# A change to a kernel

A Trainium2 kernel in Tile. Each change is traced through the code before it is run; then its result is given, and at the end why.

## The inputs

From the reference program:

~~~python
D_MODEL = 1024
BATCH = 1
SEQ = 512
DEPTH = 1
CTX_LEN = 256
GRID_W = 64
CHUNK = 64
EPS = 1e-6
GLA_HEADS = 4
GLA_DK = 64
GLA_DV = 128
GLA_INNER = GLA_HEADS * GLA_DV
GLA_RANK = 16
GLA_GATE_NORM = 16.0
SSD_HEADS = 8
SSD_P = 64
SSD_N = 64
SSD_GROUPS = 2
SSD_INNER = SSD_HEADS * SSD_P
SSD_CONV_DIM = SSD_INNER + 2 * SSD_GROUPS * SSD_N
CONV_K = 3
D_MIX = GLA_INNER + SSD_INNER
D_FF = -(-8 * D_MODEL // (3 * 256)) * 256
PROJ_SIZES = (GLA_HEADS * GLA_DK, GLA_HEADS * GLA_DK, GLA_INNER, GLA_INNER, 2 * GLA_RANK,
              SSD_INNER, SSD_CONV_DIM, 2 * SSD_HEADS)
D_IN_PROJ = sum(PROJ_SIZES)
PROJ_SPLITS = tuple(int(s) for s in np.cumsum(PROJ_SIZES)[:-1])
DEPTH_2 = 2
N_BRANCH = 4
BRANCH_WIDTH = 256
HEAD_DIM = 64
N_HEADS = BRANCH_WIDTH // HEAD_DIM
MLA_Q_RANK = 256
MLA_KV_RANK = 128
MLA_NOPE_DIM = 64
MLA_ROPE_DIM = 32
MLA_V_DIM = BRANCH_WIDTH // N_HEADS
ROPE_BASE = 10000.0
CONV_CH = BRANCH_WIDTH
CONV_WIDTH = 31
FORGET_BIAS_INIT = 3.0
TOP_K = 2
def setup_inputs(seed=0):
    out = dict(first_inputs(seed))
    for name, value in second_inputs(seed + 1).items():
        if name != "x":
            out[name + "_2"] = value
    return out
def setup_inputs(seed=0):
    import zlib
    import numpy as np
    out = dict(_drawn_inputs(seed))
    spreads = {}
    factors = {'conv_b': 4.02,
     'gla_bg_f': 2.769,
     'gla_bg_b': 2.969,
     'b_gate_2': 8.0,
     'b_forget_2': 56.232,
     'mla_q_norm_2': 8.0,
     'mla_kv_norm_2': 8.0,
     'conv_b_2': 6.546,
     'conv_ln_g_2': 7.291,
     'conv_ln_b_2': 8.0,
     'b_router_group_2': 4.623,
     'b_router_expert_2': 6.121}
    for name, (base, spread) in spreads.items():
        noise = np.random.default_rng([zlib.crc32(name.encode()), seed]).standard_normal(out[name].shape)
        drawn = base * np.exp(spread * noise) if base else spread * noise
        out[name] = jnp.asarray(drawn.astype(out[name].dtype))
    for name, factor in factors.items():
        out[name] = (out[name] * factor).astype(out[name].dtype)
    return out
~~~

## The kernel

This version passes the check below. Parts that the changes do not touch are left out, as marked.

~~~python
from contextlib import ExitStack, nullcontext, nullcontext
import numpy as np
import concourse.bass as bass
import concourse.tile as tile
from concourse import mybir
F32 = mybir.dt.float32
F32R = mybir.dt.float32r
BF = mybir.dt.bfloat16
I32 = mybir.dt.int32
AF = mybir.ActivationFunctionType
OP = mybir.AluOpType
AX = mybir.AxisListType.X
PSUM = bass.MemoryType.PSUM
DRAM = bass.MemoryType.DRAM
D = 1024
T = 512
TC = 256
TA = T + TC
NEG = -1.0e30
FF = 2816
NFT = FF // 128
ORDER = (2, 0, 1, 3)
ALPHA = 4.0 ** 0.25
KEEP = {30, 31}
class Cols:
    def __init__(self):
        self.at = {}
        self.parts = []
        self.n = 0
    def add(self, name, a):
        a = np.ascontiguousarray(a)
        self.at[name] = self.n
        self.parts.append(a)
        self.n += a.shape[-1]
def per_part(v):
    return np.asarray(v).reshape(-1, 128).T
def kpack(w):
    k, n = w.shape
    return w.reshape(k // 128, 128, n).transpose(1, 0, 2)
def flat(parts):
    return np.concatenate([np.ascontiguousarray(p).reshape(-1) for p in parts])
def pack(i):
# ... lines 43 to 45 left out
    a["ctx"] = i["ctx"].reshape(TC, D)
    a["cT"] = np.ascontiguousarray(np.stack([per_part(i["c"][0]), per_part(i["c_ctx"])], axis=2))
    w = kpack(i["w_mod"][0]).reshape(128, 8, 24, 256).transpose(2, 0, 1, 3)
    a["wmod"] = np.ascontiguousarray(w).reshape(24, 128, 2048)
    wi = kpack(i["w_in"][0])
    q, k, v, r, lr, z, xbc, dt = np.split(wi, np.cumsum([256, 256, 512, 512, 32, 512, 768])[:7], axis=2)
    lrdt = np.concatenate([lr, dt], axis=2)
    units = [xbc[:, :, 0:256], xbc[:, :, 256:512], xbc[:, :, 512:768], lrdt, k, v[:, :, :256], v[:, :, 256:], q,
             r[:, :, :256], r[:, :, 256:], z[:, :, :256], z[:, :, 256:]]
# ... lines 55 to 61 left out
    wgt, wup = kpack(i["w_gate"][0]), kpack(i["w_up"][0])
    a["wff"] = flat([np.concatenate([wgt[:, :, 128 * f:128 * f + 128], wup[:, :, 128 * f:128 * f + 128]], axis=2)
                     for f in range(NFT)])
    wd = kpack(i["w_down"][0])
# ... lines 66 to 68 left out
    V = C1
# ... lines 70 to 72 left out
    cw = i["conv_w"][0].reshape(9, 768)
    V.add("convw", np.concatenate([per_part(cw[t]) for t in range(9)], axis=1))
    V.add("convb", per_part(i["conv_b"][0]))
    V.add("bgf", per_part(i["gla_bg_f"][0]))
# ... lines 77 to 79 left out
    V = C2
    for l in range(2):
        g = lambda n: i[n + "_2"][l]
        w = kpack(g("w_in"))
        cq, ckv, kr, sb, cv, fx, ff, gt = np.split(w, np.cumsum([256, 128, 32, 768, 512, 768, 4])[:7], axis=2)
        swp = lambda m: np.concatenate([m[..., 16:], m[..., :16]], axis=-1)
        units = [cq]
        units += [np.concatenate([cv[:, :, 128 * f:128 * f + 128], cv[:, :, 256 + 128 * f:384 + 128 * f]], axis=2) for f in range(2)]
        units += [np.concatenate([ckv, kr, swp(kr), ff], axis=2)]
        units += [x[:, :, 256 * n:256 * n + 256] for x in (sb, fx) for n in range(3)]
        a[f"win{l}"] = flat(units)
# ... lines 91 to 95 left out
        a[f"mla{l}"] = np.ascontiguousarray(np.concatenate(
            [np.concatenate([un, ur.reshape(128, 2, 128), swp(ur).reshape(128, 2, 128)], axis=2).reshape(128, 1024),
             uk[..., :64].reshape(128, 256), uk[..., 64:].reshape(128, 256)], axis=1)).reshape(-1)
        wb = [kpack(m) for m in g("w_branch")]
        a[f"wbr{l}"] = flat([wb[n][:, :, 512 * h:512 * h + 512] for n in ORDER for h in range(2)])
        wo = kpack(g("w_o"))
        a[f"wo{l}"] = flat([wo[:, :, 256 * c:256 * c + 256] for c in range(4)])
        a[f"wr{l}"] = np.ascontiguousarray(np.concatenate([kpack(g("w_router_group")), kpack(g("w_router_expert"))], axis=2))
        ge = np.concatenate([g("w_exp_gate").reshape(32, 8, 128, 256), g("w_exp_up").reshape(32, 8, 128, 256)], axis=3)
        a[f"weg{l}"] = np.ascontiguousarray(ge.transpose(0, 2, 1, 3)).reshape(32, 128, 4096)
        de = g("w_exp_down").reshape(32, 2, 128, 1024)
        a[f"wed{l}"] = np.ascontiguousarray(de.reshape(32, 2, 128, 2, 512).transpose(0, 2, 3, 1, 4)).reshape(32, 128, 2048)
        V.add(f"bgate{l}", per_part(g("b_gate")))
        V.add(f"cw{l}", np.concatenate([per_part(g("conv_w")[t]) for t in range(31)], axis=1))
        V.add(f"cb{l}", per_part(g("conv_b")))
        V.add(f"cg{l}", per_part(g("conv_ln_g")))
# ... lines 112 to 117 left out
    for n, c in enumerate((C0, C1, C2)):
        a[f"cst{n}"] = np.ascontiguousarray(np.concatenate(c.parts, axis=1))
    R = Cols()
    R.add("alog", np.concatenate([i["a_log_f"][0], i["a_log_b"][0]]))
# ... lines 122 to 126 left out
    for l in range(2):
        for n in ("ln1_g", "ln1_b", "ln2_g", "ln2_b"):
            R.add(f"{n}{l}", i[n + "_2"][l])
        R.add(f"br{l}", np.concatenate([i["b_router_group_2"][l], i["b_router_expert_2"][l]]))
    a["rows"] = np.concatenate(R.parts)
    return a, (C0, C1, C2), R
def consts():
# ... lines 134 to 148 left out
    C1.add("sel", s)
    C1.add("selb", np.repeat(s[:, :1], 128, axis=1))
    C1.add("hm", np.stack([(p < 64), (p >= 64)], axis=1).astype(f))
    C2.add("strict", np.where(r > c, 0, NEG).astype(f))
    C2.add("stri", (r < c).astype(f))
# ... lines 154 to 160 left out
class K:
    def __init__(self, tc, aps, out, C, R, dbg=None):
        self.tc, self.nc, self.i, self.out = tc, tc.nc, aps, out
        self.R, self.C, self.dbg = R, C, dbg
        self.ct = {}
        self.es = ExitStack()
        self.cst = self.es.enter_context(tc.tile_pool(name="cst", bufs=1))
        self.wraw = self.es.enter_context(tc.tile_pool(name="wraw", bufs=3))
        self.wsp = self.es.enter_context(tc.tile_pool(name="wsp", bufs=6))
        self.small = self.es.enter_context(tc.tile_pool(name="small", bufs=3))
        self.xp = self.es.enter_context(tc.tile_pool(name="xp", bufs=1, reuse_waits="tile"))
        self.consts(0, self.cst)
    def pair(self):
        return [self.xp.tile([128, 8, T], F32R, name=n) for n in ("xH", "xL")]
    def dump(self, name, ap):
        if self.dbg is not None and name in self.dbg:
            self.nc.gpsimd.dma_start(self.dbg[name], ap)
    def flat_ap(self, name, off, p, n):
        t = self.i[name]
        return bass.AP(tensor=t.tensor, offset=t.offset + off, ap=[[n, p], [1, n]])
    def load(self, name, off, n):
        R = self.wraw.tile([128, 2048], F32, name="R")
        self.last = self.nc.sync.dma_start(R[:, :n], self.flat_ap(name, off, 128, n))
        return R
    def row(self, name, off, n, p=128):
        t = self.i["rows"]
        return bass.AP(tensor=t.tensor, offset=t.offset + self.R.at[name] + off, ap=[[0, p], [1, n]])
    def consts(self, n, pool):
        t = pool.tile([128, self.C[n].n], F32, name=f"ct{n}")
        self.nc.gpsimd.dma_start(t, self.i[f"cst{n}"])
        for name, a in self.C[n].at.items():
            self.ct[name] = t, a
    def vec(self, name, c=0, n=1):
        t, a = self.ct[name]
        return t[:, a + c:a + c + n]
    def con(self, name, n=128):
        return self.vec(name, 0, n)
    def split(self, ap, n, lo=None):
        nc = self.nc
        H = self.wsp.tile([128, 512], F32R, name="H")
        L = self.wsp.tile([128, 512], F32R, name="L")
        nc.scalar.copy(H[:, :n], ap)
        (lo or nc.vector).tensor_sub(L[:, :n], ap, H[:, :n])
        return H, L
    def mm3(self, out, aH, aL, bH, bL, first, last):
        mm = self.nc.tensor.matmul
        mm(out, aH, bH, start=first, stop=False)
        mm(out, aH, bL, start=False, stop=False)
        mm(out, aL, bH, start=False, stop=last)
    def held(self, R, kt, w, WH, WL, lo=None):
        nc = self.nc
        hk = 512 // w
        v = R[:, :kt * w].rearrange("p (k w) -> p k w", w=w)
        for k0 in range(0, kt, hk):
            s = slice(k0, min(kt, k0 + hk))
            nc.scalar.copy(WH[:, s], v[:, s])
            (lo or nc.vector).tensor_sub(WL[:, s], v[:, s], WH[:, s])
        return [(WH[:, k], WL[:, k]) for k in range(kt)]
    def halves(self, R, kt, w, lo=None):
        v = R[:, :kt * w].rearrange("p (k w) -> p k w", w=w)
        hk = 512 // w
        res = []
        for k0 in range(0, kt, hk):
            k1 = min(kt, k0 + hk)
            H, L = self.split(R[:, k0 * w:k1 * w], (k1 - k0) * w, lo and lo[k0 // hk])
            Hv, Lv = (t[:, :(k1 - k0) * w].rearrange("p (k w) -> p k w", w=w) for t in (H, L))
            res += [(Hv[:, k - k0], Lv[:, k - k0]) for k in range(k0, k1)]
        return res
    def o1(self, R, kt, w, cts, toks, alloc, evac, lo=None):
        self.o1_s(self.halves(R, kt, w, lo), kt, cts, toks, alloc, evac)
    def o1_s(self, ks, kt, cts, toks, alloc, evac):
        for ci, (c0, m) in enumerate(cts):
            ps = alloc(ci)
            for k in range(kt):
                H, L = ks[k]
                for (xH, xL), t0, n, o in toks[ci] if isinstance(toks, dict) else toks:
                    self.mm3(ps[:m, o:o + n], H[:, c0:c0 + m], L[:, c0:c0 + m],
                             xH[:, k, t0:t0 + n], xL[:, k, t0:t0 + n], k == 0, k == kt - 1)
            evac(ci, ps)
    def o2a(self, R, kt, w, tts, alloc, evac, lo=None):
        self.o2a_s(self.halves(R, kt, w, lo), kt, tts, alloc, evac, 0, w)
    def o2a_s(self, ks, kt, tts, alloc, evac, c0, n):
        for (xH, xL), t, to in tts:
            ps = alloc(to)
            s = slice(t * 128, t * 128 + 128)
            for k in range(kt):
                H, L = ks[k]
                self.mm3(ps[:, :n], xH[:, k, s], xL[:, k, s], H[:, c0:c0 + n], L[:, c0:c0 + n], k == 0, k == kt - 1)
            evac(to, ps)
    def o2b(self, name, off, kts, xH, xL, kbase, alloc, evac):
# ... lines 251 to 253 left out
        for n in kts:
            R = self.load(name, off, n * 512)
# ... lines 256 to 264 left out
    def mul_res(self, ps, xH, xL, tt, ks, k0, nk):
        s = slice(tt * 128, tt * 128 + 128)
        for k, (H, L) in enumerate(ks, k0):
            self.mm3(ps, xH[:, k, s], xL[:, k, s], H, L, k == 0, k == nk - 1)
    def rsqrt1(self, y, v, w):
        nc = self.nc
        t = self.small.tile([128, 1], F32, name="rs_u")
        nc.vector.tensor_scalar(y.bitcast(I32), v.bitcast(I32), -0.5, 1597463007.0, op0=OP.mult, op1=OP.add)
        for _ in range(3):
            nc.vector.scalar_tensor_tensor(t, y, w, y, op0=OP.mult, op1=OP.mult)
            nc.vector.scalar_tensor_tensor(y, t, 1.5, y, op0=OP.add, op1=OP.mult)
    def rsqrt(self, y, v, n):
        nc = self.nc
        t = self.small.tile([128, 64], F32, name="rs_t")[:, :n]
        nc.vector.tensor_scalar(y.bitcast(I32), v.bitcast(I32), -0.5, 1597463007.0, op0=OP.mult, op1=OP.add)
        for _ in range(3):
            nc.vector.tensor_mul(t, y, y)
            nc.vector.scalar_tensor_tensor(t, t, -0.5, v, op0=OP.mult, op1=OP.mult)
            nc.vector.scalar_tensor_tensor(y, t, 1.5, y, op0=OP.add, op1=OP.mult)
class Mod:
    def __init__(self, k, bank):
        self.k, self.bank = k, bank
    def unit(self, u):
        k, nc = self.k, self.k.nc
        R = k.load("wmod", u * 128 * 2048, 2048)
        p = self.bank()
        Rv = R.rearrange("p (k w) -> p k w", w=256)
        for kt in range(8):
            g = kt % 4
            nc.tensor.matmul(p[32 * g:32 * g + 32, :256], k.SC[:, kt, :], Rv[:, kt, :], start=kt < 4, stop=kt >= 4)
        row = k.wsp.tile([128, 512], F32, name="row", tag="H")[:, :256]
        nc.scalar.copy(row, p[:, :256])
        return row
    def cols(self, us, between=None):
        k, nc = self.k, self.k.nc
        rows = []
# ... lines 301 to 312 left out
    def scale(self, c0, gain, name):
        k = self.k
        s = k.c1p.tile([128, 8, 2], F32, name=name)
        g = k.vec(gain, 0, 8)[:, :, None].to_broadcast([128, 8, 2])
        k.nc.vector.scalar_tensor_tensor(s, k.mT[:, c0:c0 + 8], 1.0, g, op0=OP.add, op1=OP.mult)
        return s
    def rowvec(self, u0, post, M, n0):
        k, nc = self.k, self.k.nc
        for n in (n0,):
            u = u0 + n
            nb = k.wsp.tile([128, 2, 256], F32, name="nb", tag="L")
# ... lines 324 to 331 left out
def block1_start(k):
    tc, nc = k.tc, k.nc
    V, A, G = nc.vector, nc.scalar, nc.gpsimd
# ... lines 335 to 337 left out
    cH = xtp.tile([128, 8, TC], F32R, name="cH")
    cL = xtp.tile([128, 8, TC], F32R, name="cL")
    with ExitStack() as es:
        P = lambda name, bufs, **kw: es.enter_context(tc.tile_pool(name=name, bufs=bufs, reuse_waits="tile", **kw))
# ... lines 342 to 344 left out
        cT = m1.tile([128, 8, 2], F32, name="cT")
        nc.sync.dma_start(cT, i["cT"])
        k.SC = k.c1p.tile([128, 8, 32], F32, name="SC")
        k.mT = k.c1p.tile([128, 48, 2], F32, name="mT")
        G.memset(k.SC, 0.0)
        A.activation(k.SC[:, :, 0:2], cT, AF.Silu)
        xin = [m1.tile([128, D], F32, name=f"xin{t}") for t in range(6)]
        junk = m1.tile([128, D], F32, name="junk")
        ss = m1.tile([128, 6], F32, name="ss")
        rst = m1.tile([128, 6], F32, name="rst")
        def tokens(n):
            ts = ((0, 1), (2, 3), (4, 5), ())[n]
            for t in ts:
                nc.sync.dma_start(xin[t], (i["x"] if t < 4 else i["ctx"])[128 * (t % 4):128 * (t % 4) + 128])
            for t in ts:
                A.activation(junk, xin[t], AF.Square, accum_out=ss[:, t:t + 1])
            if ts:
                c = slice(ts[0], ts[1] + 1)
                V.tensor_scalar(ss[:, c], ss[:, c], 1.0 / D, 1e-6, op0=OP.mult, op1=OP.add)
                k.rsqrt(rst[:, c], ss[:, c], 2)
                A.activation(xin[ts[0]], xin[ts[0]], AF.Copy, scale=rst[:, ts[0]:ts[0] + 1])
                V.tensor_scalar(xin[ts[1]], xin[ts[1]], rst[:, ts[1]:ts[1] + 1], None, op0=OP.mult)
        md = Mod(k, lambda: ps.tile([128, 512], F32, name="bk"))
# ... lines 368 to 370 left out
        for kt in range(8):
            p = pp.tile([128, TA], F32, name="bk2", bufs=3)
            for t in range(6):
                nc.tensor.transpose(p[:, t * 128:t * 128 + 128], xin[t][:, kt * 128:kt * 128 + 128], k.con("ident"))
            h = mp.tile([128, TA], F32, name="h", bufs=3)
# ... lines 376 to 385 left out
def block1_mixer(k, hl, hc):
    tc, nc = k.tc, k.nc
    V, A, G = nc.vector, nc.scalar, nc.gpsimd
# ... lines 389 to 391 left out
    with ExitStack() as es:
        P = lambda name, bufs, **kw: es.enter_context(tc.tile_pool(name=name, bufs=bufs, reuse_waits="tile", **kw))
        es_g = ExitStack()
        gl = es_g.enter_context(tc.tile_pool(name="gl", bufs=1, side="right", reuse_waits="tile"))
        one = P("one", 1)
        t3p = P("t3", 4)
        t3 = lambda: t3p.tile([128, TA], F32, name="t3")
        off = 0
        def nxt(n):
            nonlocal off
            R = k.load("win", off, 8 * n)
            off += 128 * 8 * n
            return R
        xs_tok = one.tile([128, 6, 512], F32, name="xs_tok")
        b_tok = one.tile([128, 6, 128], F32, name="b_tok")
        bT = one.tile([128, TA], F32, name="bT")
        cTt = one.tile([128, T], F32, name="cTt")
        lrdt = gl.tile([48, TA], F32, name="lrdt")
        kT = gl.tile([128, 2, TA], F32, name="kT")
        vt = one.tile([128, 6, 512], F32, name="vtok")
        qT = gl.tile([128, 2, T], F32, name="qT")
        cum = gl.tile([128, 2, 2, TA], F32, name="cum")
        viol = one.tile([128, 32], F32, name="viol")
        mup = one.tile([128, 128], I32, name="mup")
        sm = lambda name, n=16: one.tile([128, 6, n], F32, name=name)
        dtt, av, cumd, ncm, ecum, etot, wst = (sm(n) for n in ("dtt", "av", "cumd", "ncm", "ecum", "etot", "wst"))
        rw = one.tile([128, 40], F32, name="rw")
# ... lines 419 to 422 left out
        bfm = one.tile([128, 3, 128], BF, name="bfm")
        for n, c in enumerate((ident, k.con("mnf"), k.con("mnb"))):
            G.tensor_copy(bfm[:, n], c)
        with ExitStack() as e2:
            P2 = lambda name, bufs, **kw: e2.enter_context(tc.tile_pool(name=name, bufs=bufs, reuse_waits="tile", **kw))
            pp = P2("pp", 2, space=PSUM)
            ps = P2("ps", 2, space=PSUM)
            bank = lambda *_: ps.tile([128, 512], F32, name="bk")
            bank2 = lambda *_: pp.tile([128, TA], F32, name="bk2")
            cvp = P2("cv", 2)
            ep = P2("ep", 1)
            wg = ep.tile([32, 512], F32, name="wg")
            G.dma_start(wg, i["wg"])
            rmask = ep.tile([128, TA], F32, name="rmask")
            G.memset(rmask, 1.0)
            G.memset(rmask[:, 0:TA:128], 0.0)
            def conv_ev(ft, p):
                ctxp = ft < 5
                xp = cvp.tile([128, 10, 66], F32, name="xp")
                xc = cvp.tile([128, 258], F32, name="xc")
# ... lines 443 to 450 left out
                E = V
# ... lines 452 to 471 left out
            def turn(n):
                for _ in range(n):
                    ft, o = pend.pop(0)
                    q = pp.tile([128, TA], F32, name="tq", bufs=1)
                    for t in range(6):
                        nc.tensor.transpose(q[:, t * 128:t * 128 + 128], o[:, t * 128:t * 128 + 128], ident)
                    A.copy(b_tok if ft == 4 else xs_tok[:, :, ft * 128:ft * 128 + 128], q.rearrange("p (t c) -> p t c", c=128))
# ... lines 479 to 543 left out
            na = one.tile([128, 16], F32, name="na")
# ... lines 545 to 568 left out
            rt = k.xtp.tile([128, 4, 512], F32, name="rt", tag="cH")
            zt = k.xtp.tile([128, 4, 512], F32, name="zt", tag="cL")
# ... lines 571 to 576 left out
        rb = lambda: ps.tile([128, 512], F32, name="rb", bufs=4)
        md = Mod(k, lambda: ps.tile([128, 512], F32, name="md"))
        ar1 = k.xp.tile([128, 4096], F32, name="ar1", tag="xH")
        ar2 = k.xp.tile([128, 4096], F32, name="ar2", tag="xL")
# ... lines 581 to 583 left out
        sgp = one.tile([128, 2, 8, 256], F32, name="sgp")
# ... lines 585 to 587 left out
        et = one.tile([128, 2, 2, 6], F32, name="et")
        def gla_up(S, new, ft, c, ket, e):
            p = rb()
            mm(p[:, :256], ket, vt[:, c, 256 * ft:256 * ft + 256], start=True, stop=True)
            for hh in range(2):
                r, cc = slice(64 * hh, 64 * hh + 64), slice(128 * hh, 128 * hh + 128)
                if S is None:
                    V.tensor_copy(new[r, cc], p[r, cc])
                else:
                    V.scalar_tensor_tensor(new[r, cc], S[r, cc], e[r], p[r, cc], op0=OP.mult, op1=OP.add)
        for ft in range(2):
# ... lines 599 to 601 left out
            for d in range(2):
                cv = cum[:, ft, d].rearrange("p (c t) -> p c t", t=128)
                e0 = 127 if d == 0 else 0
                arg = t3p.tile([128, 4, 128], F32, name="t3")
                V.tensor_tensor(arg, cv[:, 0:4], cv[:, 0:4, 64:65].to_broadcast([128, 4, 128]), op=OP.subtract)
                V.tensor_scalar(arg, arg, 480.0, -480.0, op0=OP.min, op1=OP.max)
                qf[d] = two.tile([128, 4, 128], F32, name=f"qf{d}", bufs=1)
                kf[d] = two.tile([128, 4, 128], F32, name=f"kf{d}", bufs=1)
# ... lines 610 to 616 left out
                ke = t3p.tile([128, 6, 128], F32, name="t3")
# ... lines 618 to 620 left out
                kt = two.tile([128, 5, 128], F32, name="ket")
# ... lines 622 to 655 left out
        fl = one.tile([1, 1], F32, name="fl")
        V.reduce_sum(fl, pv[0:1, :32], axis=AX)
        fi = one.tile([1, 1], I32, name="fi")
        V.tensor_copy(fi, fl)
        rv = nc.values_load(fi[0:1, 0:1], min_val=0, max_val=8192)
        with tc.If(rv > 0):
            with tc.For_i(0, 128, 1) as it:
                ci = one.tile([128, 2, 2, 4], F32, name="ci")
                qi = one.tile([128, 2, 4], F32, name="qi")
                mi = one.tile([128, 2], F32, name="mi")
# ... lines 666 to 673 left out
                for ft in range(2):
                    for c in range(4):
                        pg = rb()
                        qs = two.tile([128, 2], F32, name="qs")
                        V.tensor_scalar(qs, k.con("hm", 2), qi[:, ft, c:c + 1], None, op0=OP.mult)
                        for d in range(2):
                            e = t3p.tile([128, 128], F32, name="t3")
# ... lines 681 to 685 left out
                        t1 = two.tile([128, 2], F32, name="gt1")
# ... lines 687 to 691 left out
        k.xr = k.es.enter_context(tc.tile_pool(name="xrp", bufs=1, side="right", reuse_waits="tile")).tile([128, 4, D], F32, name="xr")
        nc.sync.dma_start(k.xr, i["x"].rearrange("(t p) d -> p t d", p=128))
        k.mpool = ExitStack()
        mp = k.mpool.enter_context(tc.tile_pool(name="mvec", bufs=1, side="right", reuse_waits="tile"))
        k.M2 = mp.tile([128, D], F32, name="M2")
        k.M5 = mp.tile([128, D], F32, name="M5")
        def ssd_up(S, new, d, c):
            xw = two.tile([128, 8, 64], F32, name="xw")
# ... lines 700 to 719 left out
        ys = one.tile([128, 4, 6], F32, name="ys")
        junk = one.tile([128, 256], F32, name="jk")
        for c in range(4):
            cur, nx = (c + 1) % 2, c % 2
            cs = slice(c * 128, c * 128 + 128)
            rs = two.tile([128, 6], F32, name="rsm", bufs=2)
            cg = two.tile([128, 2, 128], F32, name="cg", tag="ket")
# ... lines 727 to 731 left out
            psy = ps.tile([128, 512], F32, name="psy")
            for g in range(2):
                E = []
                for d in range(2):
# ... lines 736 to 741 left out
                    e = two.tile([128, 4, 128], F32, name=f"{'qk'[g]}f{d}", bufs=1)
# ... lines 743 to 751 left out
            y = t3p.tile([128, 8, 64], F32, name="t3")
            G.tensor_tensor(y, xs_tok[:, c].rearrange("p (h e) -> p h e", e=64),
                            rw[:, 32:40][:, :, None].to_broadcast([128, 8, 64]), op=OP.mult)
            for d in range(2):
# ... lines 756 to 758 left out
                t = t3p.tile([128, 8, 64], F32, name="t3")
# ... lines 760 to 771 left out
            py = ps.tile([128, 512], F32, name="py", bufs=2)
# ... lines 773 to 803 left out
def block1_tail(k, oH, oL):
    tc, nc = k.tc, k.nc
    V, A, G = nc.vector, nc.scalar, nc.gpsimd
    i = k.i
    xr = k.xr
    with ExitStack() as es:
        es.enter_context(k.mpool)
        P = lambda name, bufs, **kw: es.enter_context(tc.tile_pool(name=name, bufs=bufs, reuse_waits="tile", **kw))
        ps = P("ps", 8, space=PSUM)
        one, two = P("one", 1), P("two", 2)
        bank = lambda *_: ps.tile([128, 512], F32, name="bk")
        ident = k.con("ident")
        junk = one.tile([128, 512], F32, name="junk")
        y = one.tile([128, 4, D], F32, name="y")
        sq = one.tile([128, 4, 2], F32, name="sq")
        def evac(half, first=True, last=True):
            def f(t, p):
                o = y[:, t, 512 * half:512 * half + 512]
                if first:
                    A.copy(o, p)
                else:
                    V.tensor_tensor(o, o, p, op=OP.add)
                if last:
                    A.activation(junk, o, AF.Square, accum_out=sq[:, t, half:half + 1])
            return f
        def sums(t, a, b, eps):
            v, w, rs = (two.tile([128, 1], F32, name=n, bufs=4) for n in ("rv", "rw", "rr"))
            V.tensor_scalar(b, b, D * eps, None, op0=OP.add)
            V.tensor_scalar(v, a, b, 1.0 / D, op0=OP.add, op1=OP.mult)
            V.tensor_scalar(w, a, b, -0.5 / D, op0=OP.add, op1=OP.mult)
            k.rsqrt1(rs, v, w)
            return rs
        def residual(t, M):
            rs = sums(t, sq[:, t, 1:2], sq[:, t, 0:1], 1e-6)
            V.scalar_tensor_tensor(y[:, t], y[:, t], rs, M, op0=OP.mult, op1=OP.mult)
            V.tensor_add(xr[:, t], xr[:, t], y[:, t])
        uH = one.tile([128, 11, T], F32R, name="uH")
        uL = one.tile([128, 11, T], F32R, name="uL")
        off = k.o2b("wout", 0, (4, 4), oH, oL, 0, bank, evac(0))
        ks = []
        for n in range(2):
            R = k.load("wout", off, 2048)
# ... lines 846 to 850 left out
        sx = one.tile([128, 4, 2], F32, name="sx")
        def turn(g):
            for kt in range(8):
                if kt % 2 == 0:
                    p = bank()
                o = p[:, 256 * (kt % 2):256 * (kt % 2) + 256]
                for j in range(2):
                    nc.tensor.transpose(o[:, 128 * j:128 * j + 128], y[:, 2 * g + j, 128 * kt:128 * kt + 128], ident)
                h = two.tile([128, 256], F32, name="h")
                s = slice(256 * g, 256 * g + 256)
                V.tensor_scalar(h, o, k.a4[:, kt, 0:1], k.mT[:, 24 + kt, 0:1], op0=OP.mult, op1=OP.add)
                A.activation(fH[:, kt, s], o, AF.Identity, scale=k.a4[:, kt, 0:1], bias=k.mT[:, 24 + kt, 0:1])
                (G if kt % 2 else V).tensor_sub(fL[:, kt, s], h, fH[:, kt, s])
# ... lines 864 to 872 left out
        w0 = [k.xtp.tile([128, 8, 256], F32R, name=n) for n in ("cH", "cL")]
        first = [k.held(first[0], 8, 256, *w0), k.halves(first[1], 8, 256)]
        fps = [[bank(), bank()] for f in range(2)]
        for g in range(2):
            turn(g)
            s = slice(256 * g, 256 * g + 256)
            for f in range(2):
                for ci in range(2):
                    for kt in range(8):
                        H, L = first[f][kt]
# ... lines 883 to 885 left out
        for s in range(2):
            for f in range(11):
                got = {}
                def ev(ci, p, f=f, got=got):
                    if ci == 0:
                        g = two.tile([128, T], F32, name="sg")
                        A.activation(g, p, AF.Silu)
                        got["g"] = g
                    else:
                        h = two.tile([128, T], F32, name="hh")
                        V.tensor_tensor(h, got["g"], p, op=OP.mult)
                        A.copy(uH[:, f], h)
                        G.tensor_sub(uL[:, f], h, uH[:, f])
# ... lines 899 to 901 left out
                else:
                    R = k.load("wff", (11 * s + f) * 128 * 2048, 2048)
# ... lines 904 to 906 left out
        w0 = [k.xtp.tile([128, 4, 512], F32R, name=n) for n in ("cH", "cL")]
        ks = []
        for m in (4, 4, 3):
            R = k.load("wdn", off, m * 512)
# ... lines 911 to 921 left out
class LN:
    def __init__(self, k, g, b, np, junk=None):
        self.k, self.g, self.b, self.np, self.junk = k, g, b, np, junk
        self.st = {}
    def sums(self, t, h):
        if t not in self.st:
            self.st[t] = self.k.small.tile([128, 4], F32, name="lst", bufs=4)
        return self.st[t][:, h:h + 1]
    def half(self, t, h):
        k = self.k
        if t not in self.st:
            self.st[t] = k.small.tile([128, 2, 6], F32, name="bst", bufs=4)
        k.nc.vector.bn_stats(self.st[t][:, h], k.xr[:, t, 512 * h:512 * h + 512])
    def finish(self, t):
        k, nc = self.k, self.k.nc
        V, A, G = nc.vector, nc.scalar, nc.gpsimd
        small = lambda name, n=1: k.small.tile([128, n], F32, name=name, bufs=4)
# ... lines 939 to 955 left out
        for h in range(2):
            x = k.xr[:, t, 512 * h:512 * h + 512]
            A.activation(x, x, AF.Identity, bias=n, scale=r)
            E = G if h and t < self.np else V
            E.tensor_mul(x, x, self.g[h])
            E.tensor_add(x, x, self.b[h])
def rope_tables(k):
    nc = k.nc
    V, A, G = nc.vector, nc.scalar, nc.gpsimd
# ... lines 965 to 968 left out
    for yd in k.yd:
# ... lines 970 to 973 left out
    G.dma_start(pi, bass.AP(tensor=t.tensor, offset=t.offset, ap=[[0, 128], [1, T]]))
# ... lines 975 to 995 left out
def transposed_split(k, bank, xH, xL, t):
    nc = k.nc
    for h in range(2):
        p = bank()
        for c in range(4):
            nc.tensor.transpose(p[:, 128 * c:128 * c + 128], k.xr[:, t, 512 * h + 128 * c:512 * h + 128 * c + 128],
                                k.con("ident"))
        pv = p.rearrange("p (c t) -> p c t", c=4)
        o = slice(4 * h, 4 * h + 4), slice(128 * t, 128 * t + 128)
        nc.scalar.copy(xH[:, o[0], o[1]], pv)
        nc.vector.tensor_sub(xL[:, o[0], o[1]], pv, xH[:, o[0], o[1]])
def layer_mix(k, l):
    tc, nc = k.tc, k.nc
    V, A, G = nc.vector, nc.scalar, nc.gpsimd
# ... lines 1010 to 1012 left out
    with ExitStack() as es:
        P = lambda name, bufs, **kw: es.enter_context(tc.tile_pool(name=name, bufs=bufs, reuse_waits="tile", **kw))
        es_a = ExitStack()
        pa = P("pa", 1, space=PSUM)
        bank = lambda *_: pa.tile([128, 512], F32, name="bk", bufs=3)
        pbank = lambda *_: pa.tile([128, 512], F32, name="pj")
        abank = lambda *_: pa.tile([128, 512], F32, name="sc", bufs=2)
        tbank = lambda *_: pa.tile([128, 512], F32, name="pt")
        obank = lambda *_: pa.tile([128, 512], F32, name="ov")
        def yst():
            t = k.big([2, 2, 512], F32R)
            return t[:, 0], t[:, 1]
# ... lines 1025 to 1033 left out
        def nxt(n):
            nonlocal off
            R = k.load(f"win{l}", off, 8 * n)
            off += 128 * 8 * n
            return R
        fx = s1.tile([128, T], F32, name="fx")
        krf = s1.tile([128, T], F32, name="krf")
        css = s1.tile([128, 4, 2], F32, name="css")
        crs = s1.tile([128, 4, 2], F32, name="crs")
        pA = es_a.enter_context(tc.tile_pool(name="pA", bufs=1, reuse_waits="tile"))
        ctk = [pA.tile([128, 384], F32, name=f"ctk{t}") for t in range(4)]
        junk = pA.tile([128, 256], F32, name="junk")
        cH = pA.tile([128, 3, T], F32R, name="cH")
        cL = pA.tile([128, 3, T], F32R, name="cL")
        hp = pA.tile([128, 2, 542], F32, name="hp")
        def cqev(c, n):
            def f(t, p):
                A.copy(ctk[t][:, 256 * c:256 * c + n], p[:, :n])
                A.activation(junk[:, :n], ctk[t][:, 256 * c:256 * c + n], AF.Square, accum_out=css[:, t, c:c + 1])
            return f
# ... lines 1054 to 1059 left out
        hb = s1.tile([128, 32], F32, name="hb")
        V.tensor_scalar(hb, k.vec(f"bgate{l}", 0, 32), 0.5, None, op0=OP.mult)
        cw = s1.tile([128, 62], F32, name="cw")
        V.tensor_scalar(cw, k.vec(f"cw{l}", 0, 62), 0.5, None, op0=OP.mult)
        idb = s1.tile([128, 128], BF, name="idb")
        V.tensor_copy(idb, ident)
        mcb = s1.tile([128, 128], BF, name="mcb")
        V.tensor_copy(mcb, k.con("mnb"))
        msb = s1.tile([128, 128], BF, name="msb")
# ... lines 1069 to 1074 left out
            def cev(ci, p, f=f, got=got):
                if ci == 0:
                    got["a"] = p
                else:
                    t = mb[:, f]
                    A.activation(t, p, AF.Tanh, scale=0.5)
                    V.scalar_tensor_tensor(hp[:, f, 30:542], t, 1.0, got["a"], op0=OP.add, op1=OP.mult)
            k.o1(nxt(256), 8, 256, cts, lat, bank, cev)
        taps = [(f, t) for t in range(31) for f in range(2)]
        def conv(n):
            while taps and n:
                n -= 1
                f, t = taps.pop(0)
                src, w = hp[:, f, t:t + 512], cw[:, 2 * t + f:2 * t + f + 1]
                if t == 0:
                    V.tensor_scalar(acc[:, f], src, w, k.vec(f"cb{l}", f), op0=OP.mult, op1=OP.add)
                else:
                    V.scalar_tensor_tensor(acc[:, f], src, w, acc[:, f], op0=OP.mult, op1=OP.add)
        R = nxt(196)
# ... lines 1094 to 1109 left out
        def qkv(v):
            t = k.big([2, 2, 512])
            q, kk = t[:, 0], t[:, 1]
            conv(10)
            k.o1(nxt(256), 8, 256, cts, lat, bank, lambda ci, p: A.activation(q[:, ci], p, AF.Copy, scale=0.125))
            conv(10)
            k.o1(nxt(256), 8, 256, cts, lat, bank, lambda ci, p: A.copy(kk[:, ci], p))
            conv(10)
            k.o2a(nxt(256), 8, 256, tts, bank, lambda t, p: A.copy(v[:, t], p[:, :256]))
            return q, kk, v
# ... lines 1120 to 1133 left out
        R = k.load(f"mla{l}", 0, 1536)
# ... lines 1135 to 1142 left out
        def uqev(ci, p):
            if ci < 4:
                A.copy(qh[ci // 2][0:64, ci % 2], p[0:64])
            elif ci == 4:
                V.tensor_mul(rpt, p, k.cos)
            else:
                V.tensor_mul(rpu, p, k.sin)
                G.tensor_add(rpt, rpt, rpu)
# ... lines 1151 to 1167 left out
        et = lambda: pB.tile([128, 512], F32, name="e", bufs=2)
        ut = lambda: pB.tile([128, 512], F32, name="u", bufs=2)
        ptt = lambda: pB.tile([128, 512], F32, name="ptt", bufs=3)
        tgt = lambda: pB.tile([128, 512], F32, name="tg", bufs=8)
# ... lines 1172 to 1181 left out
        cv = s1.tile([128, 4], F32, name="cvv")
        cr = s1.tile([128, 4], F32, name="cvr")
# ... lines 1184 to 1197 left out
        def gates(n):
            b = ORDER.index(n)
            tg = []
            def gev(d):
                def f(ci, p):
                    t = tgt()
                    A.activation(t, p, AF.Tanh, scale=0.5, bias=hb[:, 8 * n + 2 * d + ci:8 * n + 2 * d + ci + 1])
                    tg.append(t)
                return f
            for d in range(4):
                R = k.load(f"wgt{l}", (4 * b + d) * 128 * 2048, 2048)
                k.o1(R, 8, 256, cts, lat, bank, gev(d))
            return tg
        def branch(n, tg, yH, yL, alloc=pbank):
            b = ORDER.index(n)
            def pev(c0):
                def f(ci, p):
                    o, t = (mb if c0 else ma)[:, ci], tg[c0 + ci]
                    if b == 0:
                        V.scalar_tensor_tensor(o, t, 1.0, p, op0=OP.add, op1=OP.mult)
                    else:
                        V.scalar_tensor_tensor(t, t, 1.0, p, op0=OP.add, op1=OP.mult)
                        G.tensor_add(o, o, t)
                return f
            for h in range(2):
                R = k.load(f"wbr{l}", (2 * b + h) * 128 * 1024, 1024)
                k.o1(R, 2, 512, [(128 * c, 128) for c in range(4)], [((yH, yL), 0, T, 0)], alloc, pev(4 * h))
        def attend(kind, q, kk, v, scale, yH, yL, osc):
            for pr_ in range(2):
                for qt in range(4):
                    N = 128 * qt + 128
                    qs = slice(128 * qt, 128 * qt + 128)
                    pts = []
                    mx = k.small.tile([128, 2], F32, name="amx")
                    sm = k.small.tile([128, 2], F32, name="asm")
# ... lines 1233 to 1284 left out
        attend("fox", *fxq, 1.0, dH, dL, 1.0)
        k.dump(f"yd{l}", dH.bitcast(F32))
        branch(1, gates(1), bH, bL)
        branch(3, gates(3), dH, dL, abank)
# ... lines 1289 to 1298 left out
        def oev(c):
            def f(t, p):
                m = tgt()
                A.activation(m[:, :256], p[:, :256], AF.Copy, scale=0.5)
                s = xr[:, t, 256 * c:256 * c + 256]
                V.scalar_tensor_tensor(s, s, ALPHA, m[:, :256], op0=OP.mult, op1=OP.add)
                if c % 2:
                    ln.half(t, c // 2)
                if c == 3:
                    ln.finish(t)
            return f
        mt = [((mH, mL), t, t) for t in range(4)]
        ks = []
        for c in range(4):
            R = k.load(f"wo{l}", c * 128 * 2048, 2048)
# ... lines 1314 to 1323 left out
def layer_moe(k, l):
    tc, nc = k.tc, k.nc
    V, A, G = nc.vector, nc.scalar, nc.gpsimd
    mm = nc.tensor.matmul
    i, xr = k.i, k.xr
    ident = k.con("ident")
    xd, yd = k.xd[l], k.yd[l]
    units = 0
    def raw(src):
        nonlocal units
        n = units % 11
        units += 1
        R = k.big([2048]) if n < 8 else k.wraw.tile([128, 2048], F32, name="R")
        with tc.issue_after(k.last.ins) if units < 12 else nullcontext():
            nc.sync.dma_start(R, src)
        return R
    with ExitStack() as es:
        P = lambda name, bufs, **kw: es.enter_context(tc.tile_pool(name=name, bufs=bufs, reuse_waits="tile", **kw))
        s1 = P("m1", 1)
        pp = P("mps", 1, space=PSUM)
        gb = lambda: pp.tile([128, 512], F32, name="gb", bufs=2)
        db = lambda: pp.tile([128, 512], F32, name="db", bufs=2)
        xb = lambda: pp.tile([128, 512], F32, name="xb", bufs=3)
        hb = lambda: pp.tile([128, 512], F32, name="hb")
        XS = [k.xp.tile([128, 4, 2 * T], F32, name=f"XS{n}", tag=t) for n, t in enumerate(("xH", "xL"))]
        wr = k.wsp.tile([128, 512], F32, name="wr", tag="L")[:, :288].rearrange("p (k n) -> p k n", n=36)
        nc.scalar.dma_start(wr, i[f"wr{l}"])
        br = s1.tile([128, 36], F32, name="br")
        nc.scalar.dma_start(br, k.row(f"br{l}", 0, 36))
        L = k.wsp.tile([128, 512], F32, name="lg", tag="L")[:, :144].rearrange("p (t n) -> p t n", n=36)
        for t in range(4):
            nc.scalar.dma_start(xd[128 * t:128 * t + 128], xr[:, t])
            pl = gb()
            for h in range(2):
# ... lines 1358 to 1360 left out
                xT = k.wsp.tile([128, 4, 128], F32, name="xT", tag="L" if h else "H")
# ... lines 1362 to 1366 left out
        rt = lambda shape, name: s1.tile([128] + shape, F32, name=name)
        k.dump(f"L{l}", L)
        it = k.con("iota", 256)
        def first(vals, n, oh, mx):
            V.reduce_max(mx, vals, axis=AX)
            V.tensor_tensor(oh, vals, mx[:, :, None].to_broadcast([128, 4, n]), op=OP.is_ge)
            V.scalar_tensor_tensor(oh, oh, -100.0, it[:, None, 0:n].to_broadcast([128, 4, n]), op0=OP.mult, op1=OP.add)
            mi = rt([4], "mi")
            V.tensor_reduce(mi, oh, axis=AX, op=OP.min)
            V.tensor_tensor(oh, oh, mi[:, :, None].to_broadcast([128, 4, n]), op=OP.is_equal)
        bc = lambda a, n: a[:, :, None].to_broadcast([128, 4, n])
# ... lines 1378 to 1381 left out
        tmp = k.wsp.tile([128, 4, 4, 32], F32, name="tmp", tag="L")
        se = tmp[:, 2]
        Mb = s1.tile([128, 4, 32], BF, name="Mb")
# ... lines 1385 to 1387 left out
        M = [rt([4, 32], "M0"), rt([4, 32], "M1")]
# ... lines 1389 to 1392 left out
        p = gb()
        mm(p[:, 0:128], k.strib, Mb.rearrange("p t e -> p (t e)"), start=True, stop=False)
        for t in range(3):
            mm(p[:, 32 * t + 32:128], k.oneb, Mb[:, t:t + 1].to_broadcast([128, 3 - t, 32]), start=False, stop=t == 2)
        for t in range(4):
            mm(p[:, 128:160], k.oneb, Mb[:, t], start=t == 0, stop=t == 3)
        cnt, st, sw = rt([32], "cnt"), rt([32], "st"), rt([32], "sw")
        wi = s1.tile([128, 32], I32, name="wi")
# ... lines 1401 to 1408 left out
        for j in range(2):
            if j == 0:
                V.tensor_tensor(se, pv, stb, op=OP.add)
            V.tensor_tensor(tm[j], se, M[j], op=OP.mult)
            V.reduce_sum(pos[:, j], tm[j], axis=AX)
        tid = rt([4], "tid")
        V.tensor_scalar(tid, it[:, 0:4], 128.0, k.con("pid", 1), op0=OP.mult, op1=OP.add)
        p8 = pos.rearrange("p j t -> p (j t)")
        ge, bl, sl = rt([8, 9], "ge"), rt([2, 4, 8], "bl"), rt([8], "sl")
        V.tensor_tensor(ge, p8[:, :, None].to_broadcast([128, 8, 9]), k.con("bnd", 9)[:, None, :].to_broadcast([128, 8, 9]), op=OP.is_ge)
        V.reduce_sum(sl, ge[:, :, 1:9], axis=AX)
        V.scalar_tensor_tensor(sl, sl, -128.0, p8, op0=OP.mult, op1=OP.add)
        V.tensor_sub(bl.rearrange("p j t b -> p (j t) b"), ge[:, :, 0:8], ge[:, :, 1:9])
# ... lines 1422 to 1424 left out
        for j in range(2):
            R = k.wsp.tile([128, 4, 128], F32, name="Rx", tag="H")
# ... lines 1427 to 1430 left out
        xi = s1.tile([128, 8], I32, name="xi")
        V.tensor_copy(xi, q[:, 0:8])
        ep = P("ep", 2)
        for b in range(8):
            x = ep.tile([128, D], F32, name="xg", tag=("ey", "eH", "eL")[b % 3])
            G.indirect_dma_start(out=x, out_offset=None, in_=xd, in_offset=bass.IndirectOffsetOnAxis(ap=xi[:, b:b + 1], axis=0),
                                 bounds_check=T - 1, oob_is_err=False)
            for h in range(2):
                p = xb()
# ... lines 1440 to 1443 left out
        for j in range(2):
            V.tensor_tensor(tm[j], stb, M[j], op=OP.mult)
            V.reduce_sum(sj[j], tm[j], axis=AX)
            V.tensor_sub(rk[j], pos[:, j], sj[j])
        def window():
            V.tensor_scalar(sw, st, 2.0 * T - 128, None, op0=OP.min)
            V.tensor_copy(wi, sw)
# ... lines 1451 to 1453 left out
        def places():
            for j in range(2):
                V.tensor_scalar(wsj, sj[j], 2.0 * T - 128, None, op0=OP.min)
                V.tensor_sub(wx[j], pos[:, j], wsj)
                V.tensor_scalar(bad, rk[j], 0.0, None, op0=OP.is_lt)
                V.scalar_tensor_tensor(bad, rk[j], 128.0, bad, op0=OP.is_ge, op1=OP.add)
                V.scalar_tensor_tensor(wx[j], bad, 1000.0, wx[j], op0=OP.mult, op1=OP.add)
# ... lines 1461 to 1465 left out
        gp = rt([4], "gp")
        V.reduce_sum(gp, gn, axis=AX)
        V.tensor_scalar(m1, m2, 1.0, None, op0=OP.add)
        V.tensor_mul(m1, m1, gp)
# ... lines 1470 to 1478 left out
        ix = s1.tile([128, 32], I32, name="ix")
        tk = [rt([32], "tk0"), rt([32], "tk1")]
        ws, z = rt([32], "ws"), rt([32], "z")
        def tables():
            places()
            q = hb()
            for n in range(8):
                j, t = n // 4, n % 4
                R = k.wsp.tile([128, 128], F32, name="Rt", tag="L")
# ... lines 1488 to 1491 left out
            V.scalar_tensor_tensor(tk[0], q[:, 0:32], -1.0, z, op0=OP.add, op1=OP.add)
            V.tensor_copy(ix, tk[0])
            V.tensor_scalar(z, tk[0], float(T), -float(T), op0=OP.is_ge, op1=OP.mult)
            V.tensor_add(tk[0], tk[0], z)
# ... lines 1496 to 1498 left out
        mc = rt([4], "mc")
        V.reduce_max(mc[:, 0:1], cnt, axis=AX)
        for n in (1, 2, 3):
            V.tensor_scalar(mc[:, n:n + 1], mc[:, 0:1], 128.0 * n, None, op0=OP.is_gt)
        nx = s1.tile([128, 1], I32, name="nx")
        V.reduce_sum(mc[:, 0:1], mc[:, 1:4], axis=AX)
        V.tensor_copy(nx, mc[:, 0:1])
        def at(ap):
            E = mybir.EngineType
            v = nc.values_load(ap, engines=(E.Activation, E.DVE, E.Pool), min_val=0, max_val=2 * T - 128,
                               skip_runtime_bounds_check_because="bounded by the minimum taken above")
            return bass.ds(v, 128)
        def up(wg, w):
            eH = ep.tile([128, 8, 128], F32R, name="eH")
            eL = ep.tile([128, 8, 128], F32R, name="eL")
# ... lines 1514 to 1522 left out
            s = ep.tile([128, 256], F32, name="es")
# ... lines 1524 to 1526 left out
        def down(h, wd):
# ... lines 1528 to 1530 left out
            hH = ep.tile([128, 2, 128], F32R, name="hH")
            hL = ep.tile([128, 2, 128], F32R, name="hL")
# ... lines 1533 to 1540 left out
        def scatter(pd, e):
            y = ep.tile([128, D], F32, name="ey")
            w = ws[:, e:e + 1]
            A.activation(y[:, :512], pd[0], AF.Copy, scale=w)
            V.tensor_scalar(y[:, 512:], pd[1], w, None, op0=OP.mult)
            G.indirect_dma_start(out=yd, out_offset=bass.IndirectOffsetOnAxis(ap=ix[:, e:e + 1], axis=0), in_=y,
                                 in_offset=None, bounds_check=2 * T - 1, oob_is_err=False)
        def keep(pd, w, t0, t1, pool, tag):
            y = k.big([2, 2, 512], F32R)
            for h in range(2):
                A.activation(y[:, 0, h], pd[h], AF.Copy, scale=w)
                V.scalar_tensor_tensor(y[:, 1, h], pd[h], w, y[:, 0, h], op0=OP.mult, op1=OP.subtract)
            ST = pool.tile([128, 512], F32R, name="ST", tag=tag)
            V.tensor_scalar(ST[:, 0:256], it, t0, None, op0=OP.is_equal)
            V.tensor_scalar(ST[:, 256:512], it, t1, None, op0=OP.is_equal)
            return ST, y
        def combine(kept, ln=None):
            for t in range(4):
# ... lines 1559 to 1569 left out
                if ln:
                    ln.finish(t)
                    if l == 1:
                        nc.sync.dma_start(k.out[128 * t:128 * t + 128], xr[:, t])
        weg, wed = i[f"weg{l}"], i[f"wed{l}"]
        kept = []
        def load(e):
            return [raw(weg[e][:, 2048 * u:2048 * u + 2048]) for u in range(2)] + [raw(wed[e])]
        def finish(e, h, wd):
            pd = down(h, wd)
            if e not in KEEP:
                scatter(pd, e)
            else:
                kept.append(keep(pd, ws[:, e:e + 1], tk[0][:, e:e + 1], tk[1][:, e:e + 1], ep, "ey"))
        def readback(t):
            ya = k.big([2, D])
            for j in range(2):
                nc.sync.dma_start(ya[:, j], yd[T * j + 128 * t:T * j + 128 * t + 128])
            return ya
        later = None
        W = load(0)
        for e in range(32):
            w, W = W, load(e + 1) if e < 31 else None
            if e == 30:
                lgb = k.big([2, D])
                nc.sync.dma_start(lgb[:, 0], k.row(f"ln2_g{l}", 0, D))
                nc.sync.dma_start(lgb[:, 1], k.row(f"ln2_b{l}", 0, D))
            h = up(w[:2], at(wi[0:1, e:e + 1]) if e else slice(0, 128))
            if later:
# ... lines 1599 to 1605 left out
        with tc.If(rv > 0):
            with tc.For_i(0, rv, 1):
# ... lines 1608 to 1613 left out
                with tc.For_i(0, 32, 1) as ev:
                    de = bass.ds(ev, 1)
                    c0 = s1.tile([128, 1], I32, name="c0")
                    cw = s1.tile([128, 3], F32, name="cw")
# ... lines 1618 to 1628 left out
        ln = LN(k, [lgb[:, 0, :512], lgb[:, 0, 512:]], [lgb[:, 1, :512], lgb[:, 1, 512:]], 4, k.wsp.tile([128, 512], F32, name="ljunk", tag="H"))
        combine(kept, ln)
        k.dump(f"xo{l}", xr)
def body(tc, aps, out, C, R, dbg=None):
    k = K(tc, aps, out, C, R, dbg)
    nc = k.nc
    with k.es:
        dp = k.es.enter_context(tc.tile_pool(name="dp", bufs=1, space=DRAM))
        k.xd = [dp.tile([T, D], F32, name=f"xd{l}") for l in range(2)]
        k.yd = [dp.tile([2 * T, D], F32, name=f"yd{l}") for l in range(2)]
        if aps.get("x1") is None:
            with tc.tile_pool(name="xtp", bufs=1) as k.xtp, tc.tile_pool(name="c1", bufs=1) as k.c1p:
# ... lines 1641 to 1644 left out
        else:
            k.xr = k.es.enter_context(tc.tile_pool(name="xrp", bufs=1, side="right", reuse_waits="tile")).tile([128, 4, D], F32, name="xr")
            nc.sync.dma_start(k.xr, aps["x1"].rearrange("(t p) d -> p t d", p=128))
        k.c2 = k.es.enter_context(tc.tile_pool(name="c2", bufs=1, reuse_waits="tile"))
        k.consts(2, k.c2)
        k.cos, k.sin = (k.c2.tile([128, T], F32, name=n) for n in ("cos", "sin"))
        k.strib, k.oneb = (k.c2.tile([128, 128], BF, name=n) for n in ("strib", "oneb"))
        bp = k.es.enter_context(tc.tile_pool(name="big", bufs=8, reuse_waits="tile"))
        k.big = lambda shape, dt=F32: bp.tile([128] + shape, dt, name="B", tag="B")
# ... lines 1654 to 1656 left out
def kernel(**inputs):
    import concourse.bacc as bacc
    from concourse.bass_utils import run_bass_kernel_spmd
    arrays, C, R = pack(inputs)
    nc = bacc.Bacc("TRN2", target_bir_lowering=False, num_devices=1)
    aps, dram = {}, {}
    for name, a in arrays.items():
        dram[f"in_{name}_dram"] = a
        aps[name] = nc.dram_tensor(f"in_{name}_dram", a.shape, mybir.dt.from_np(a.dtype), kind="ExternalInput").ap()
    out = nc.dram_tensor("out_0_dram", (T, D), F32, kind="ExternalOutput").ap()
    with tile.TileContext(nc, schedule_with_timeline_sim=True) as tc:
        body(tc, aps, out, C, R)
    r = run_bass_kernel_spmd(nc, [dram], core_ids=[0])
    return r.results[0]["out_0_dram"].reshape(1, T, D)
~~~

## The check

Each version is built for the chip and then run in the instruction-level simulator with its race detector on. The run must end, and the outputs must be finite and agree with the reference within bounds. A version can fail by a data race, a semaphore race, a deadlock, NaN or inf, wrong values, a read of memory that it has not written, or a refusal by the build. The simulator fills memory that was never written with NaN and refuses most reads of bytes that still belong to an earlier tile. Tile gives a tile its slot at its first write; tiles of one tag take their slots in the order in which the code first writes them, while other ready work may be reordered; a deadlock over slots is found when the kernel is built. The race detector takes semaphore waits and drains, with what follows from them, as order. Queue order serves between TensorE's matmuls and transposes, except in the row-tile case below; on another engine it does not order a compute instruction's write after an earlier compute instruction's read, whatever the distance. It also counts as data races, when nothing orders them, two engines on one PSUM bank and 32-partition quadrant, reads included; two matmuls from different row tiles of one tiling mode into one bank and quadrant; and two Pool instructions in which different Q7 cores both read or both write the same 16 partitions, the cores being counted from each operand's start partition. A wait on an engine's compute instruction covers its earlier compute instructions. Most reads of SBUF or PSUM bytes last written under another tensor's name are refused, padding included.

## Change 1, to the kernel above

~~~diff
--- before.py
+++ after.py
@@ -21,7 +21,7 @@
 NFT = FF // 128
 ORDER = (2, 0, 1, 3)
 ALPHA = 4.0 ** 0.25
-KEEP = {30, 31}
+KEEP = {28, 29, 30, 31}
 class Cols:
     def __init__(self):
         self.at = {}
@@ -1543,8 +1543,10 @@
             w = ws[:, e:e + 1]
             A.activation(y[:, :512], pd[0], AF.Copy, scale=w)
             V.tensor_scalar(y[:, 512:], pd[1], w, None, op0=OP.mult)
-            G.indirect_dma_start(out=yd, out_offset=bass.IndirectOffsetOnAxis(ap=ix[:, e:e + 1], axis=0), in_=y,
-                                 in_offset=None, bounds_check=2 * T - 1, oob_is_err=False)
+            n = G.indirect_dma_start(out=yd, out_offset=bass.IndirectOffsetOnAxis(ap=ix[:, e:e + 1], axis=0), in_=y,
+                                     in_offset=None, bounds_check=2 * T - 1, oob_is_err=False)
+            tc.declare_no_dep(n.ins, group=f"rows{l}", reason="distinct rows")
+            tc.add_to_no_dep_group(f"rows{l}", n.ins)
         def keep(pd, w, t0, t1, pool, tag):
             y = k.big([2, 2, 512], F32R)
             for h in range(2):
~~~

### Trace

1. Hunks in order.
   - Hunk 1: `KEEP` grows from {30, 31} to {28, 29, 30, 31}. Experts 28 and 29 go from `scatter` to `keep`. This touches `kept`, the `k.big` tag "B" (8 slots), the `ep` tag "ey" (2 slots) and DRAM `yd`.
   - Hunk 2: in `scatter`, the indirect DMA is named `n`. `tc.declare_no_dep` and `tc.add_to_no_dep_group` then put it in group `rows0` or `rows1`. This touches the write-after-write edges on `yd`.

2. Routing through `finish`. `if e not in KEEP: scatter(pd, e)`, else `kept.append(keep(pd, ws[:, e:e + 1], tk[0]..., tk[1]..., ep, "ey"))`. Expert 0 scatters, 15 scatters, 27 scatters last; 28, 29, 30 and 31 are kept. So `kept` ends with four (ST, y) pairs, against two before. The table columns 28 and 29 of `ws` and `tk` are indexed exactly as 30 and 31 are, and all these tables are 32 wide, so no index leaves its tile.

3. The values of the moved experts. Their rows of `yd` are no longer scattered. Is something unwritten read back? `rope_tables` has a loop `for yd in k.yd:` whose body is left out, so its effect cannot be quoted. Kept experts already had unscattered rows in the same buffer, so the kind of row is not new; the point stays unconfirmed for lack of the body.

4. The "ey" slots. `ep = P("ep", 2)` gives each tag two slots. Users of "ey" are the gather tiles `xg` (b = 0, 3, 6), the `y` of `scatter`, and `ST = pool.tile([128, 512], F32R, name="ST", tag=tag)`. An ST is 512 × 4 = 2048 bytes per partition, below the 4096 of `y`, so the slot size does not grow. By hand:
   - scatters 26 and 27 hold the two slots until their DMAs have read them;
   - ST of 28 takes the slot of 26, and ST of 29 the slot of 27;
   - ST of 30 needs the slot of 28's ST, and ST of 31 that of 29's.

   With the old set, the STs of 30 and 31 filled both slots and nobody asked for a third.

5. When does 28's ST become free? A tile is released after all its accessors. The list `kept` is consumed by `combine(kept, ln)`, printed after the fallback `with tc.If(rv > 0):`. Inside `combine` the loop `for t in range(4):` has a body partly left out, but the call hands it all four pairs at once. Expert 30's `keep` comes in the expert loop or just after it, before `combine(kept, ln)` in the code.

6. Could the scheduler pull the readers of 28's ST forward? The readers sit after the `If`, a block scheduled as a discrete unit. Expert 31's work, including its `keep`, belongs to the main path. The final combination must also take 30's pair, whose ST cannot be written until 28's ST is released, and 28's ST is read for each of four token tiles. Tiles of one tag are first written in code order, so the third ST cannot go around. The wait closes on itself: ST of 30 waits on the combination, and the combination waits on ST of 30.

7. Could `kept` be drained earlier in the left-out lines 1599 to 1605? `combine` has a default `ln=None`, which suggests another caller, possibly the fallback. `kept` is a single list, filled only by the printed append, and is passed whole to the final call. Even an earlier reader would leave that final read pending, so it would not release the slot. The cycle stands.

8. The "B" slots. Four `y` of [2, 2, 512] F32R are 8192 bytes each, equal to [2048] F32, so no growth. Live near the end: four kept, `lgb`, and weights. Expert 31 loads units 93 to 95, 93 % 11 = 5, 6, 7, all from `k.big`. Four + one + three is 8, with `ya` of `readback` still to come. This is tight, and secondary to step 6.

9. Dropping the order between scatters. Is that a race on `yd`? Each (token, choice) has its own row position, and `bounds_check=2 * T - 1` drops padding indices, so real writes land on distinct rows. How the detector treats the declared group is not printed; the Trainium skill's DMA page says two DMAs on one engine are not ordered, so distinct rows carry the whole argument. A later `readback` is not a group member in the printed lines, so its dependence on the scatters is not named as dropped.

10. Weighing. The slot cycle on "ey" holds on every schedule and is met while building. A race on `yd` is only possible and would need a run. The forecast is a deadlock over slots, found at build.

Verdict before the run: it deadlocks (chance of passing: 4 in 100).

### Result

The version deadlocked.

~~~text
DeadlockException: Deadlock detected!
Tile ST_15326 (needed by I-15327, InstTensorScalarPtr from kernel.py::1556) is waiting for a slot of tag 'ey' of pool 'ep' (bufs=2); all of that tag's slots are held by ST_15073, ST_15198.
Tile B_15321 (needed by I-15322, InstActivation from kernel.py::1553) is waiting for a slot of tag 'B' (without tag= or offset=, a tile's tag is its name) of pool 'big' (bufs=8); all of that tag's slots are held by B_15068, B_15080, B_15082, B_15193, B_15201, B_15204, B_15207, B_15210.
If the tiles on a line above must be live at the same time, raise bufs= for their tag or give some of them another tag.
  line 1669, in kernel: with tile.TileContext(nc, schedule_with_timeline_sim=True) as tc:
~~~

## Trying a fix

Steps 4 to 6 found the 'ey' line: `ST_15073` and `ST_15198`, of experts 28 and 29, fill its two slots, so `ST_15326` of expert 30 waits for a combination that needs it. The 'B' line is a second shortage, set off by the same `KEEP` line. Eight slots likely hold the products of 28 and 29, the down weights of 31, `lgb` and four `ya`; `B_15321` is expert 30's product, a ninth. Finally four products, four `ya` and `lgb` also make nine. This repair is to hold four STs in two slots and move `lgb` out of 'B'. An ST takes 2048 of a slot's 4096 bytes, so two can share. `lgb` is first used after the `If`. The fallback likely keeps one more product, which can follow its weights in `wraw`.

~~~diff
--- before.py
+++ after.py
@@ -1548,10 +1548,19 @@
             tc.declare_no_dep(n.ins, group=f"rows{l}", reason="distinct rows")
             tc.add_to_no_dep_group(f"rows{l}", n.ins)
-        def keep(pd, w, t0, t1, pool, tag):
-            y = k.big([2, 2, 512], F32R)
+        pairs = []
+        def keep(pd, w, t0, t1, pool, tag, half=None):
+            if half is None:
+                y = k.wraw.tile([128, 2, 2, 512], F32R, name="R")
+            else:
+                y = k.big([2, 2, 512], F32R)
             for h in range(2):
                 A.activation(y[:, 0, h], pd[h], AF.Copy, scale=w)
                 V.scalar_tensor_tensor(y[:, 1, h], pd[h], w, y[:, 0, h], op0=OP.mult, op1=OP.subtract)
-            ST = pool.tile([128, 512], F32R, name="ST", tag=tag)
+            if half is None:
+                ST = pool.tile([128, 512], F32R, name="ST", tag=tag)
+            else:
+                if half == 0:
+                    pairs.append(pool.tile([128, 2, 512], F32R, name="ST", tag=tag))
+                ST = pairs[-1][:, half]
             V.tensor_scalar(ST[:, 0:256], it, t0, None, op0=OP.is_equal)
             V.tensor_scalar(ST[:, 256:512], it, t1, None, op0=OP.is_equal)
@@ -1583,5 +1592,5 @@
                 scatter(pd, e)
             else:
-                kept.append(keep(pd, ws[:, e:e + 1], tk[0][:, e:e + 1], tk[1][:, e:e + 1], ep, "ey"))
+                kept.append(keep(pd, ws[:, e:e + 1], tk[0][:, e:e + 1], tk[1][:, e:e + 1], ep, "ey", len(kept) % 2))
         def readback(t):
             ya = k.big([2, D])
@@ -1593,8 +1602,4 @@
         for e in range(32):
             w, W = W, load(e + 1) if e < 31 else None
-            if e == 30:
-                lgb = k.big([2, D])
-                nc.sync.dma_start(lgb[:, 0], k.row(f"ln2_g{l}", 0, D))
-                nc.sync.dma_start(lgb[:, 1], k.row(f"ln2_b{l}", 0, D))
             h = up(w[:2], at(wi[0:1, e:e + 1]) if e else slice(0, 128))
             if later:
@@ -1629,4 +1634,7 @@
                 (G if j else V).tensor_add(xr[:, t], xr[:, t], back[t][:, j])
         finish(*later)
+        lgb = k.wraw.tile([128, 2, D], F32, name="R")
+        nc.sync.dma_start(lgb[:, 0], k.row(f"ln2_g{l}", 0, D))
+        nc.sync.dma_start(lgb[:, 1], k.row(f"ln2_b{l}", 0, D))
         ln = LN(k, [lgb[:, 0, :512], lgb[:, 0, 512:]], [lgb[:, 1, :512], lgb[:, 1, 512:]], 4, k.wsp.tile([128, 512], F32, name="ljunk", tag="H"))
         combine(kept, ln)
~~~

Two paired ST tiles fill 'ey' exactly. In 'B', four `ya`, two products and the down weights of 30 and 31 make eight; each later product replaces weights already consumed, ending at eight. No pool grows. The fallback's product waits only for its own weights in `wraw`, and `lgb` follows the `If`. Risks are the left-out bodies of the fallback and `combine`, and whether the declared group, hidden so far by the deadlock, keeps `readback` ordered. A pass is more likely than not. Chance of passing: 70 in 100.

The patched version passed the check.

The run confirms that the slots now suffice and that the declared group passes beside four kept experts; it was not run on a chip. The patch cures the fault and keeps the whole change. It gives up loading `lgb` ahead of the `If`. The contents of "B" and the fallback's place in `wraw` were guesses at left-out lines; no run tested any hunk alone. The closing counts above, nine with `lgb` in "B" and eight without it, were too high. The last hunk's context prints `tensor_add(xr[:, t], xr[:, t], back[t][:, j])`, which appears to be the last read of the `ya` tiles, before `finish(*later)`. Expert 31's product can therefore take the slot of a `ya`, and the shortage in "B" that the message shows is the one at expert 30's product.

## Why change 1 failed

Tiles of one tag that must be live together need a slot each, as the message's own advice says. `combine(kept, ln)` reads every pair, so no ST or product in `kept` is free before it.

Before the change two experts were kept: two STs for the two slots of "ey", and two fewer products in "B", where `lgb`, the weights and the readbacks had room beside them. The second shortage follows the same rule and has to be cured as well.

On a chip. The build stops while the instructions are being ordered, so no program exists and nothing reaches a chip.

The trace in hindsight. The forecast was right. Steps 4 to 6 decided it: two slots, four STs, all read by one later call.

Step 8 called the pressure on "B" "tight, and secondary to step 6". The message shows a tile waiting there too, already at the third kept expert, so that tag was blocked and not merely tight. The step added `ya` only as "still to come" and did not carry the count past 8. Its 8 also joined tiles that need not be live together: expert 31's product is written only after `down` has read that expert's weights.

Steps 3, 5 and 7 leaned on left-out lines of `rope_tables`, `combine` and the expert loop. The result bears out the last two, as the first two STs were still held. The doubts of step 3 about unscattered rows and of step 9 about unordered scatters are settled for the check only: the patched version keeps four experts and the group, and passed.

To carry over. When a change keeps more tiles of one tag alive until a common later reader, count the tiles against `bufs` for each tag that the keeping routine writes, here both "ey" and "B".
